# A change to a kernel

A Trainium2 kernel in raw Bass. Each change is traced through the code before it is run; then its result is given, and at the end why.

## The inputs

From the reference program:

~~~python
D_MODEL = 1024
BATCH = 1
SEQ = 256
DEPTH = 2
GRID_W = 64
MEM_LEN = 256
HEAD_DIM = 64
Q_BLOCK = 128
ROPE_THETA = 10000.0
LN_EPS = 1e-5
RMS_EPS = 1e-6
NA_HEADS = 4
NA_ROWS = 8
NA_COLS = 16
GQA_HEADS = 8
GQA_KV_HEADS = 2
GQA_GROUP = GQA_HEADS // GQA_KV_HEADS
MLA_HEADS = 4
MLA_Q_RANK = 256
MLA_KV_RANK = 128
MLA_NOPE = 64
MLA_ROPE = 32
MLA_V = 64
N_BRANCH = 3
A_WIDTH = NA_HEADS * HEAD_DIM
B_WIDTH = GQA_HEADS * HEAD_DIM
C_WIDTH = MLA_HEADS * MLA_V
IN_SPLITS = (A_WIDTH, A_WIDTH, A_WIDTH,
             B_WIDTH, GQA_KV_HEADS * HEAD_DIM, GQA_KV_HEADS * HEAD_DIM,
             MLA_Q_RANK, MLA_KV_RANK, MLA_ROPE,
             N_BRANCH * D_MODEL)
IN_COLS = sum(IN_SPLITS)
MEM_HEADS = 4
MEM_HEAD_DIM = D_MODEL // MEM_HEADS
D_FF = ((8 * D_MODEL // 3 + 127) // 128) * 128
N_EXPERTS = 8
TOP_K = 2
N_DENSE = (DEPTH + 1) // 2
N_MOE = DEPTH // 2
ALPHA = (2 * DEPTH) ** 0.25
BETA = (8 * DEPTH) ** -0.25
ATT_HEADS = D_MODEL // HEAD_DIM
MAX_REACH = 2048
def setup_inputs(seed=0):
    out = dict(first_inputs(seed))
    for name, value in second_inputs(seed + 1).items():
        if name != "x":
            out[name + "_2"] = value
    return out
def setup_inputs(seed=0):
    import zlib
    import numpy as np
    out = dict(_drawn_inputs(seed))
    spreads = {}
    factors = {'na_rpb': 2.83,
     'gqa_q_norm': 8.0,
     'gqa_k_norm': 8.0,
     'mla_q_norm': 4.377,
     'mla_kv_norm': 3.814,
     'ssm_a_re_2': 200.0,
     'ssm_glu_b_2': 8.0,
     'ssm_a_im_2': 30.76,
     'ssm_log_dt_2': 34.648,
     'ssm_b_re_2': 42.792,
     'ssm_b_im_2': 42.856,
     'ssm_c_re_2': 43.44,
     'ssm_c_im_2': 42.568}
    for name, (base, spread) in spreads.items():
        noise = np.random.default_rng([zlib.crc32(name.encode()), seed]).standard_normal(out[name].shape)
        drawn = base * np.exp(spread * noise) if base else spread * noise
        out[name] = jnp.asarray(drawn.astype(out[name].dtype))
    for name, factor in factors.items():
        out[name] = (out[name] * factor).astype(out[name].dtype)
    return out
~~~

## The kernel

This version passes the check below. Parts that the changes do not touch are left out, as marked.

~~~python
import itertools
from contextlib import ExitStack, contextmanager
import numpy as np
import concourse.bass as bass
from concourse import mybir
ALU = mybir.AluOpType
ACT = mybir.ActivationFunctionType
F32 = mybir.dt.float32
U32 = mybir.dt.uint32
AX = mybir.AxisListType
P = 128
T = 256
# ... lines 13 to 56 left out
QUAD = 32
N_GROUPS, GROUP, PASSES = 2, 4, 3
LIGHT, FEW = 2 * QUAD, 3 * QUAD
SLOTS, PUT_BLOCKS = 2 * P + 2 * QUAD, 4
# ... lines 61 to 63 left out
KEY = 8
# ... lines 65 to 94 left out
class Line:
    def __init__(self, eng, sems):
        self.eng, self.sems = eng, sems
        self.seen, self.reg, self.per = {}, None, {}
    def value(self, name, count):
        if self.reg is not None and self.per.get(name):
            return self.reg * self.per[name] + count
        return count
    def at(self, name, count):
        return self.sems(name), self.value(name, count)
    def next(self, name, k=1):
        self.seen[name] = self.seen.get(name, 0) + k
        return self.at(name, self.seen[name])
    def passed(self, name, k=1):
        self.seen[name] = self.seen.get(name, 0) + k
    @contextmanager
    def loop(self, n, per):
        before = dict(self.seen)
# ... lines 113 to 117 left out
        for k, v in self.seen.items():
            d = v - before.get(k, 0)
            if d:
                assert per.get(k, 0) == d, (k, d, per.get(k))
                self.seen[k] += (n - 1) * d
class Banks:
    def __init__(self, name, n, views, filled="banks_filled", uses=0):
        self.name, self.n, self.views, self.filled = name, n, views, filled
        self.next, self.uses = 0, [uses] * n
        self.order = list(range(n))
    def emptied(self, b):
        return f"{self.name}{b}_emptied"
def program(nc, d, out, stop=None):
    ctx = ExitStack()
    with ctx:
# ... lines 133 to 135 left out
        def sems(name):
            if name not in sem_table:
                sem_table[name] = ctx.enter_context(nc.semaphore(name))
            return sem_table[name]
# ... lines 140 to 142 left out
        big_flat = sb("big", [P, NT * EVEN_IN])
# ... lines 144 to 303 left out
        pair_mem = [ctx.enter_context(nc.psum_tensor(f"pair{i}", [P, NT, 512], F32)) for i in range(2)]
        bank_mem = [ctx.enter_context(nc.psum_tensor(f"bank{i}", [P, 512], F32)) for i in range(4)]
        pairs = Banks("pair", 2, pair_mem)
        banks = Banks("bank", 4, bank_mem)
# ... lines 308 to 331 left out
        def _(pe):
# ... lines 333 to 346 left out
            def begin(ring, name, late=False, b=None):
# ... lines 348 to 350 left out
                if ring.uses[b]:
                    pe.wait_ge(*L.at(ring.emptied(b), ring.uses[b]))
                ring.uses[b] += 1
                if not late:
                    filled[ring.filled] += 1
                jobs[name] = (ring, b, filled[ring.filled], ring.uses[b])
                return ring.views[b]
            def part_done(ins, name, part):
                ring, b, _, use = jobs[name]
                filled["banks_filled"] += 1
                jobs[part] = (ring, b, filled["banks_filled"], use)
# ... lines 362 to 369 left out
            def emptied(name):
                ring, b, _, use = jobs[name]
                return L.at(ring.emptied(b), use)
# ... lines 373 to 414 left out
            def product(name, lhsT, k_tiles, widths, group):
                tiles = weight_tiles(k_tiles, widths, group)
                outs = []
                for c, k0, nk, w, _ in tiles:
                    s = next_tile()
                    n_out = -(-w // 512)
                    if k0 == 0:
                        outs = [begin(pairs, (name, c * n_out + i)) for i in range(n_out)]
# ... lines 423 to 435 left out
            def entry(name, tname, src, widths, ready, in_halves=False):
                ahead, tiles, rows = {}, {}, set()
                for t, c in ((0, 0), (1, 0), (0, 1), (1, 1)) if in_halves else ((0, 0), (0, 1), (1, 0), (1, 1)):
# ... lines 439 to 443 left out
                    if c not in tiles:
# ... lines 445 to 447 left out
                        ahead[c] = begin(pairs, (name, c), late=True)
# ... lines 449 to 463 left out
                for c in range(2, len(widths)):
                    s, w = next_tile(), widths[c]
                    o = begin(pairs, (name, c))
# ... lines 467 to 472 left out
            def product_in_steps(name, lhsT, k_tiles, widths, per_step, copied=True):
                n = 0
                for c, k0, nk, w, _ in weight_tiles(k_tiles, widths, k_tiles):
                    s = next_tile()
                    o = begin(pairs, (name, c), late=True)
# ... lines 478 to 489 left out
            def product_T(name, rhs, nk, b=None, ready=lambda k: None):
                s = next_tile()
                o = begin(pairs, name, b=b)
# ... lines 493 to 501 left out
            def partial_product(outs, lhsT, nk, start, name=None):
                s = next_tile()
                for t in range(NT):
                    for k in range(nk):
# ... lines 506 to 510 left out
                        elif name is not None and k == nk - 1 and (t == NT - 1 or name[t] != name[t + 1]):
# ... lines 512 to 574 left out
            def unread_products(n, b=None):
                if b is None:
                    b = banks.order[banks.next % len(banks.order)]
                o = begin(banks, "unread", late=True, b=b)
                for _ in range(n):
                    ins = mm(o[:, 0:P], ident, ident, start=True, stop=True)
                ins.then_inc(sems(banks.emptied(b)), 1)
            pe.wait_ge(*L.next("ident_landed", 16))
            unread_products(7, 3)
# ... lines 584 to 611 left out
            def gate_seven(l, x, where):
# ... lines 613 to 618 left out
                for label, region in ((1, "Y"), (2, "W"), (5, "Z"), (6, "Y"), (4, "V"), (3, "Z"), (7, "Y")):
# ... lines 620 to 624 left out
                    elif label == 6:
                        pe.wait_ge(*L.next("gate_second_sum_ready"))
                        pe.wait_ge(*L.next("gate_first_kept"))
                    elif label == 4:
                        pe.wait_ge(*L.next("gate_fourth_sum_ready"))
                        pe.wait_ge(*L.next("gate_corner_added"))
                    elif label == 3:
                        pe.wait_ge(*L.next("gate_fifth_kept"))
                    elif label == 7:
# ... lines 634 to 670 left out
            def pair_values(branch, m, hh, j):
                if branch == "a":
                    at = A_V + (2 * m + hh) * HD
                elif branch == "b":
# ... lines 675 to 678 left out
            def mixer(l):
# ... lines 680 to 747 left out
                pairs.next = 0
                for i in range(PAIRS + 2):
                    filling[0] = (name, i)
                    if i < PAIRS:
# ... lines 752 to 757 left out
                        o = begin(pairs, (name, "score", i))
# ... lines 759 to 769 left out
                    if 1 <= i <= PAIRS:
                        pe.wait_ge(*L.next("prob_ready"))
                        o = begin(pairs, (name, "probT", i - 1))
# ... lines 773 to 835 left out
            def dense_ffn(name, tname):
                assert tiles_used[0] == first_ffn_tile
                outs, tiles = [], []
                for t in range(NT):
                    rows_T(tname, t, h_at, ready=(("half_row_ready",), ("normed",)))
                    for c in range(2):
                        if t == 0:
                            tiles.append(next_tile())
                            outs.append(begin(pairs, (name, "up", c), late=True))
                        s = tiles[c]
                        for i in range(2):
                            for part in range(2):
                                for k in range(KD):
                                    if (c, i, part) == (0, 0, 0) and k % 4 == 0:
                                        pe.wait_ge(*emptied((tname, t, k // 4)))
                                    at = k * 512 + part * 256 + i * P
                                    ins = mm(outs[c][:, i, part * T + t * P:part * T + (t + 1) * P],
# ... lines 853 to 859 left out
            def seven_products(name, half, sums, bufs, by_token=False, first=False, second=lambda: None):
                s = next_tile()
                o = begin(pairs, name, late=True)
# ... lines 863 to 901 left out
            def first_accumulators(name):
                first = begin(pairs, (name, "A"), late=True)
# ... lines 904 to 906 left out
            def other_accumulators(name):
                second = begin(pairs, (name, "B"), late=True)
# ... lines 909 to 914 left out
            def seven_rows(name, rows, sums, tokens_of, ready, each_row, last_sum=None):
                early, later = begin(pairs, (name, "A"), late=True), begin(pairs, (name, "B"), late=True)
# ... lines 917 to 922 left out
                for i in (1, 2, 5, 6, 3, 7, 4):
                    if i == 5:
                        pe.wait_ge(*L.next(ready))
                    elif i in (6, 3):
                        pe.wait_ge(*L.next("rows_kept"))
                    elif i == 7:
                        pe.wait_ge(*L.next("sixth_row_added"))
                    elif i == 4 and last_sum:
                        pe.wait_ge(*L.next(last_sum))
                    for r in range(4):
                        if i == 1:
                            pe.wait_ge(*each_row(r))
                        a11, a12, a21, a22 = [rows(2 * r + x, t) for t in range(NT) for x in range(2)]
                        s1, s2, s3, s4 = [tokens_of[:, x, r, :] for x in range(4)]
                        t1, t2, t4 = [t[:, r, :] for t in sums]
                        tokens, block = {1: (a11, lt[:, r, 0, :]), 2: (a12, lt[:, r, 1, :]), 3: (s4, rt[:, r, 1, :]),
                                         4: (a22, t4), 5: (s1, t1), 6: (s2, t2), 7: (s3, rt[:, r, 0, :])}[i]
# ... lines 940 to 944 left out
                    elif i == (4 if last_sum else 7):
                        slot_owed[0] = f"slot{right}_used"
            def dense_down(name):
# ... lines 948 to 950 left out
                def one(i, j, r):
                    v = weights[:, slots[j], 0:1024 * FEW_DOWN[j]].rearrange("p (r k n) -> p r k n", k=2, n=1024)
                    k = 2 * (sum(FEW_DOWN[:j]) // 2 + r)
                    a11, a12, a21, a22 = [hidT[:, k + x, t * P:(t + 1) * P] for t in range(NT) for x in range(2)]
                    s1, s2, s3, s4 = [d_tokens[j][:, x, r, :] for x in range(4)]
                    t1, t2, t4 = [t[:, r, :] for t in d_sums[j]]
                    tokens, block = {1: (a11, v[:, r, 0, 0:512]), 2: (a12, v[:, r, 1, 0:512]), 3: (s4, v[:, r, 1, 512:1024]),
                                     4: (a22, t4), 5: (s1, t1), 6: (s2, t2), 7: (s3, v[:, r, 0, 512:1024])}[i]
# ... lines 959 to 985 left out
                L.passed("rows_kept")
# ... lines 987 to 1031 left out
            def few_gather_all(g):
                for k in range(KD):
                    if k == KD // 2:
                        pe.wait_ge(*L.next("count_ready"))
                        largest = pe.value_load(most_i[0:1, 0:1], min_val=0, max_val=2 * KEY * T)
                    few_gather(g, k)
                return largest
            def few_put(g):
                pe.wait_ge(*L.next("gated_ready"))
                o = begin(pairs, ("few_put", g), late=True).rearrange("p t n -> p (t n)")
# ... lines 1042 to 1079 left out
            def few_pass(q, steps, pair, name=None):
# ... lines 1081 to 1088 left out
                elif q:
# ... lines 1090 to 1108 left out
            def few_unread(n):
                o = begin(pairs, "unread", late=True)
# ... lines 1111 to 1114 left out
            def few_down(g, passes):
                outs = {}
                for q in passes:
                    o = begin(banks if q == 1 else pairs, ("few_down", g, q), late=True)
# ... lines 1119 to 1132 left out
            def few_group(g):
                for c in range(HID_CHUNKS):
                    few_up(g, c)
                for passes in DOWN_TURNS[g]:
                    few_down(g, passes)
# ... lines 1138 to 1152 left out
            def few_last_sums_ended():
                few_unread(3)
                pe.wait_ge(*emptied(("few_down", 1, 2)))
                few_last_sum_ended(1)
                for i in range(2):
                    few_sum(1, 1, i)
# ... lines 1159 to 1167 left out
            def loop_experts(n, per, body):
                before = (filled["all_filled"], list(all_pairs.uses), list(all_banks.uses), all_tiles[0])
# ... lines 1170 to 1174 left out
                for ring, b in ((all_pairs, before[1]), (all_banks, before[2])):
                    for i in range(ring.n):
                        step = ring.uses[i] - b[i]
                        assert per[ring.emptied(i)] == step, (ring.name, i, step)
                        ring.uses[i] += more * step
                all_tiles[0] += more * (all_tiles[0] - before[3])
            def counts():
                c = {"banks_filled": filled["banks_filled"]}
                for ring in (pairs, banks):
                    c.update({ring.emptied(i): ring.uses[i] for i in range(ring.n)})
# ... lines 1185 to 1191 stand in the diff
                mm(o[:, 0:8], ones, over_second[:, 0, :], start=True, stop=False)
                end(mm(o[:, 0:8], ones, over_second[:, 1, :], start=False, stop=True))
                pe.wait_ge(*L.next("chosen_ready"))
                o = begin(banks, ("places",))
# ... lines 1196 to 1224 stand in the diff
                if l == 0:
                    dense_ffn(("ffn", 0), ("hT", "ffn", l))
                else:
                    pe.wait_ge(*L.next("router_landed", 16))
                    o = begin(pairs, ("router", l), late=True)
                    for t in range(NT):
                        if t:
                            unread_products(4)
                        rows_T(("hT", "ffn", l), t, h_at, ready=(("half_row_ready",), ("normed",)))
# ... lines 1234 to 1240 left out
            def even():
                banks.next = 0
                u_tile = next_tile()
                u = begin(pairs, ("eu",), late=True, b=0)
                unread_products(9, 0)
# ... lines 1246 to 1292 left out
                def inputs(b):
                    o = begin(pairs, ("Bu", b), b=1)
                    for part in range(2):
                        for i in range(2):
                            j = 2 * b + i
                            q0 = 32 * (j % 4)
                            ins = mm(o[:, i, part * T:(part + 1) * T], ssm_b[q0:q0 + 32, part, j // 4, :],
                                     e_uT[q0:q0 + 32, j // 4, :], start=True, stop=True, tile_position=(q0, 0))
                    end(ins)
                def outputs(b):
                    pe.wait_ge(*L.next("re_ready"))
                    pe.wait_ge(*L.next("im_ready"))
                    for part in range(2):
                        for i in range(2):
                            j = 2 * b + i
                            q0, f = 32 * (j % 4), j // 4
                            ins = mm(y[q0:q0 + 32, f // 2, f % 2 * T:(f % 2 + 1) * T], ssm_c[:, part, j, :],
                                     ssm_state[b % 2][:, part, i, :], start=(part == 0), stop=(part == 1),
# ... lines 1311 to 1320 left out
                y = begin(pairs, ("ssm_y",), late=True, b=0)
# ... lines 1322 to 1338 left out
                def turned(i):
                    o = begin(banks, ("eqkT", i))
                    for part in range(2):
                        for t in range(NT):
                            at = part * T + t * P
                            ins = mm_t(o[:, at:at + P], e_qk[:, t, part * D + i * P:part * D + (i + 1) * P], ident)
# ... lines 1345 to 1353 left out
                pairs.next = 1
                for i in range(n + 2):
                    filling[0] = ("e", min(i, n))
                    if i < n:
                        pe.wait_ge(*emptied(("eqkT", i)))
                        o = begin(pairs, ("es", i))
# ... lines 1360 to 1369 left out
                    if 1 <= i <= n:
                        pe.wait_ge(*L.next("prob_ready"))
                        o = begin(pairs, ("et", i - 1))
# ... lines 1373 to 1390 left out
                pairs.next = 0
                pe.wait_ge(*L.next("even_merged"))
                even_output()
            def even_output():
                name = ("eo",)
                early, later = begin(pairs, (name, "A"), late=True), begin(pairs, (name, "B"), late=True)
# ... lines 1397 to 1401 left out
                def one(i, r):
                    part, at = (0, r) if r < 2 else (1, r - 2)
                    lt, rt = [weights[:, slots[2 * part + c], 1024 * at:1024 * at + 1024].rearrange("p (k n) -> p k n", k=2)
                              for c in range(2)]
                    rows = (e_yT, e_attT)[part]
                    a11, a12, a21, a22 = [rows[:, 2 * at + x, t * P:(t + 1) * P] for t in range(NT) for x in range(2)]
                    s1, s2, s3, s4 = [eo_tokens[part][:, x, at, :] for x in range(4)]
                    t1, t2, t4 = [t[r // 2][:, r % 2, :] for t in eo_sums]
                    tokens, block = {1: (a11, lt[:, 0, :]), 2: (a12, lt[:, 1, :]), 3: (s4, rt[:, 1, :]),
                                     4: (a22, t4), 5: (s1, t1), 6: (s2, t2), 7: (s3, rt[:, 0, :])}[i]
# ... lines 1412 to 1416 left out
                for i in (1, 2, 5):
                    if i == 5:
                        pe.wait_ge(*L.next("eo_first_sums_ready"))
                    for r in range(2):
                        one(i, r)
                for i in (1, 2, 5):
                    if i == 5:
                        pe.wait_ge(*L.next("eo_sums_ready"))
                    for r in range(2, 6):
                        if i == 1 and r % 2 == 0:
                            pe.wait_ge(*L.next("att_gated"))
                        one(i, r)
# ... lines 1429 to 1434 stand in the diff
                    for r in range(6):
                        ins = one(i, r)
                        if i == 7 and r == 0:
                            ins.then_inc(sems(f"slot{slots[0]}_used"), 1)
                        elif i == 7 and r == 1:
                            ins.then_inc(sems(f"slot{slots[1]}_used"), 1)
                        elif i == 7 and r == 2:
                            ins.then_inc(sems(f"slot{slots[2]}_used"), 1)
                        elif i == 4 and r == 0:
                            ins.then_inc(sems(f"slot{slots[3]}_used"), 1)
            def odd():
                pairs.next = 0
# ... lines 1447 to 1467 left out
                for c in range(2):
                    both, third = begin(pairs, ("do", c), late=True), begin(banks, ("do", c, "third"), late=True)
                    first, second, last = both[:, 0, :], both[:, 1, :], begin(banks, ("do", c, "last"), late=True)
                    seventh = begin(banks, ("do", c, "seventh"), late=True)[:, 0:256] if c else last[:, 0:256]
                    outs = {1: first[:, 0:256], 2: first[:, 256:512], 6: second[:, 0:256], 5: second[:, 256:512],
                            3: third[:, 0:256], 7: seventh, 4: last[:, 256:512]}
                    for i, job in ((1, ()), (2, ()), (6, ()), (5, ()), (3, ("third",)),
# ... lines 1475 to 1477 left out
                    def one(i, half):
                        tile = weights[:, slots[half], :].rearrange("p (k n) -> p k n", n=512)
                        t1, t2, t4 = do_tile_sums[half]
                        for k in range(4):
                            k1, k2 = 8 * half + k, 8 * half + 4 + k
                            a11, a12, a22 = odd_T[:, k1, 0:P], odd_T[:, k2, 0:P], odd_T[:, k2, P:T]
                            s1, s2, s3, s4 = [do_sums[half][x][:, k, :] for x in range(4)]
                            tokens, block = {1: (a11, tile[:, k, 0:256]), 2: (a12, tile[:, 4 + k, 0:256]),
                                             3: (s4, tile[:, 4 + k, 256:512]), 4: (a22, t4[:, k, :]),
                                             5: (s1, t1[:, k, :]), 6: (s2, t2[:, k, :]), 7: (s3, tile[:, k, 256:512])}[i]
# ... lines 1488 to 1490 left out
                    if c == 0:
                        for half in range(2):
                            slots.append(next_tile())
                            for i in (1, 2, 6, 5, 3, 7, 4):
# ... lines 1495 to 1501 left out
                                elif i == 4:
# ... lines 1503 to 1532 left out
            def emptied(name):
                ring, b, _, use = jobs[name]
                return L.at(ring.emptied(b), use)
# ... lines 1536 to 1539 left out
        def _(ve):
# ... lines 1541 to 1543 left out
            def link(ins):
                ins.then_inc(sems("vector_step"), 1)
                ve.wait_ge(*L.next("vector_step"))
# ... lines 1547 to 1586 left out
            def row_norm(t, g, b, halves=False):
# ... lines 1588 to 1599 left out
                L.passed("normed")
            def rows_normed():
                ve.wait_ge(*L.at("normed", L.seen["normed"]))
            def layer_norm():
                for t in range(NT):
# ... lines 1605 to 1611 left out
                    L.passed("normed")
# ... lines 1613 to 1622 left out
            def pre_row(t, g):
# ... lines 1624 to 1628 left out
                L.passed("normed")
# ... lines 1630 to 1643 left out
            def heads_scaled(name, m):
# ... lines 1645 to 1649 left out
                L.passed("prob_ready")
            def mixer(l):
# ... lines 1652 to 1746 left out
                def gate_add(x, t, c, kept, part):
                    ks = 4 * x + 2 * c
                    a, b = [v.rearrange("p (i n) -> p i n", n=P) for v in (gate_kept[:, kept, :], part)]
                    return ve.tensor_tensor(gT[:, ks:ks + 2, t * P:(t + 1) * P], a, b, ALU.add)
                def corner(x):
# ... lines 1752 to 1755 left out
                    L.passed("gate_corner_added")
# ... lines 1757 to 1768 left out
                def gate_work(i):
# ... lines 1770 to 1773 left out
                    elif i == 1:
                        fourth_sum(1)
                        corner(1)
                    elif i == 2:
# ... lines 1778 to 1783 left out
                    elif i == 3:
# ... lines 1785 to 1790 left out
                    elif i == 4:
# ... lines 1792 to 1796 left out
                    elif i == 5:
# ... lines 1798 to 1800 left out
                def merges(where):
                    for (kind, _, *branch), half in ended_in.get(where, ()):
# ... lines 1803 to 1822 left out
                for i in range(PAIRS + 2):
# ... lines 1824 to 1838 left out
                    if 1 <= i <= PAIRS:
# ... lines 1840 to 1850 left out
                        L.passed("prob_ready")
# ... lines 1852 to 1863 left out
                a11, a12, a21, a22 = [rows[:, :, x, t * P:(t + 1) * P] for t in range(NT) for x in range(2)]
                s1, s2, s3, s4 = [wo_tokens[:, i, :, :] for i in range(4)]
                link(ve.tensor_tensor(s1, a21, a22, ALU.add))
                link(ve.tensor_tensor(s2, s1, a11, ALU.subtract))
                ve.tensor_tensor(s3, a11, a21, ALU.subtract)
                ve.tensor_tensor(s4, a12, s2, ALU.subtract).then_inc(sems("wo_sums_ready"), 1)
                L.passed("wo_sums_ready")
                weight_sums(wo_tile, wo_sums, 3).then_inc(sems("wo_last_sum"), 1)
                L.passed("wo_last_sum")
# ... lines 1873 to 1888 left out
            def cross(l):
# ... lines 1890 to 1893 left out
                def summed(src):
                    sums_of_tokens(src, mem_sums).then_inc(sems("token_sums_ready"), 1)
                    L.passed("token_sums_ready")
# ... lines 1897 to 1909 left out
                def token_sums_of(m):
                    a11, a12, a21, a22 = [yT[:, 2 * m + x, t * P:(t + 1) * P] for t in range(NT) for x in range(2)]
                    s1, s2, s3, s4 = [xo_tokens[:, i, m, :] for i in range(4)]
                    link(ve.tensor_tensor(s1, a21, a22, ALU.add))
                    link(ve.tensor_tensor(s2, s1, a11, ALU.subtract))
                    ve.tensor_tensor(s3, a11, a21, ALU.subtract)
                    return ve.tensor_tensor(s4, a12, s2, ALU.subtract)
                def store(name, m):
# ... lines 1918 to 1920 left out
                    if m == MEM_HEADS - 1:
                        ins.then_inc(sems("xo_sums_ready"), 1)
                        L.passed("xo_sums_ready")
# ... lines 1924 to 1940 left out
            def route():
# ... lines 1942 to 1952 left out
                L.passed("over_second_ready")
# ... lines 1954 to 1970 left out
                ve.scalar_tensor_tensor(count_key[:, :], o[:, 0:8], float(KEY), iota8, ALU.mult, ALU.subtract).then_inc(free, 1)
# ... lines 1972 to 1974 left out
                link(ve.tensor_scalar(most[:, :], ranked[:, 4:5], float(KEY * (FEW - LIGHT)), ranked[:, 0:1], ALU.add, ALU.max))
# ... lines 1976 to 2005 left out
            def picks(g):
                for t in range(NT):
                    at = rank_place[:, t, :].rearrange("p (x g y) -> p g x y", x=2, g=2)[:, g, :, :]
                    first, third = pick[:, t, 0:2 * P], pick[:, t, 2 * P:SLOTS]
# ... lines 2010 to 2013 left out
                    ve.tensor_tensor(third.rearrange("p (y n) -> p y n", y=2),
                                     bc(const[:, C_TIME + 1 + LIGHT:C_TIME + 1 + FEW], 1, [P, 2, QUAD]),
                                     bc(at[:, 0, :], 2, [P, 2, QUAD]), ALU.is_equal).then_inc(sems("picks_ready"), 1)
                ve.wait_ge(*L.next("picks_ready", NT))
            def gated_picks(g):
                for t in range(NT):
# ... lines 2020 to 2023 left out
                    third = pick[:, t, 2 * P:SLOTS].rearrange("p (y n) -> p y n", y=2)
                    for copy_of in range(2):
# ... lines 2026 to 2029 left out
                        ins = ve.tensor_tensor(o, third, bc(at[:, 0, :], 2, [P, 2, QUAD]), ALU.mult)
                ins.then_inc(sems("gated_ready"), 1)
                L.passed("gated_ready")
# ... lines 2033 to 2052 left out
            def few_group(g):
                if g == 0:
                    few_put(0)
                    ve.wait_ge(*emptied(("few_put", 0)))
                    picks(1)
                    gated_picks(1)
                for c in range(HID_CHUNKS):
                    for q in range(PASSES):
                        w = P if q == 1 else 2 * P
                        ve.wait_ge(*L.next("few_silu_done"))
                        ve.wait_ge(*filled(("few_up", g, c, q)))
                        o, free = bank(("few_up", g, c, q))
                        ve.tensor_tensor(few_hid[:, c % 2, PASS_HID[q]:PASS_HID[q] + w],
                                         few_silu[:, (PASSES * c + q) % 4, 0:w], o[:, w:2 * w], ALU.mult).then_inc(free, 1)
                        ve.wait_ge(*emptied(("few_up", g, c, q)))
                        ins = few_turned(c, q)
                        if q == PASSES - 1:
                            ins.then_inc(sems("hidden_turned"), 1)
                            L.passed("hidden_turned")
                        if q == 1 and g == 0 and 1 <= c <= KD:
                            few_gathered(1, c - 1)
                        if q == 1 and (g, c) == (0, PUT_CHUNK):
                            few_put(1)
                        if q == 1 and g == 1 and c in SUM_CHUNKS:
                            few_sum(0, *divmod(SUM_CHUNKS.index(c), 2))
                copy(("few_down", g, 0), few_y[0], lambda o: o.rearrange("p t n -> p (t n)"))
                copy(("few_down", g, 1), few_y[1][:, 0:512], lambda o: o[:, :])
                if g == 0:
                    copy(("few_down", g, 2), few_y[2], lambda o: o.rearrange("p t n -> p (t n)"))
                else:
                    ve.wait_ge(*filled(("few_down_half", g)))
                    o, free = bank(("few_down", g, 2))
                    ve.tensor_copy(few_y[2][:, 0:512], o[:, 0, :]).then_inc(sems("last_half_ready"), 1)
                    few_sum(1, 0, 0)
                    L.passed("last_half_ready")
                    ve.wait_ge(*filled(("few_down", g, 2)))
                    ve.tensor_copy(few_y[2][:, 512:D], o[:, 1, :]).then_inc(free, 1)
# ... lines 2090 to 2101 left out
            def moe(row):
# ... lines 2103 to 2112 left out
                largest = ve.value_load(most_i[0:1, 0:1], min_val=0, max_val=2 * KEY * T)
                start = dict(L.seen)
                with ve.If(largest > KEY * FEW):
# ... lines 2116 to 2120 left out
                    for i in range(2):
                        ring, b, _, _ = jobs[("ffn", 1), "down", i]
                        ve.wait_ge(*L.at(ring.emptied(b), ring.uses[b]))
# ... lines 2124 to 2131 left out
                L.seen = dict(start)
                with ve.Else():
                    few_group(0)
                    few_group(1)
# ... lines 2136 to 2139 left out
                    for name, n in IN_FEW_STEPS.items():
                        assert L.seen[name] - start.get(name, 0) == n
# ... lines 2142 to 2159 left out
            def sums_of_tokens(src, dst):
                a11, a12, a21, a22 = [src[:, 4 * j:4 * j + 4, t * P:(t + 1) * P] for t in range(NT) for j in range(2)]
                s1, s2, s3, s4 = dst
                link(ve.tensor_tensor(s1, a21, a22, ALU.add))
                link(ve.tensor_tensor(s2, s1, a11, ALU.subtract))
                ve.tensor_tensor(s3, a11, a21, ALU.subtract)
                return ve.tensor_tensor(s4, a12, s2, ALU.subtract)
# ... lines 2167 to 2199 left out
            def crossed_chunk(name, c):
# ... lines 2201 to 2217 left out
                L.passed("gate_summed")
# ... lines 2219 to 2229 left out
            def sums_of_down(j):
# ... lines 2231 to 2238 left out
                a11, a12, a21, a22 = [a[:, :, x, t * P:(t + 1) * P] for t in range(NT) for x in range(2)]
                s1, s2, s3, s4 = [d_tokens[j][:, i, :, :] for i in range(4)]
                ve.tensor_tensor(s1, a21, a22, ALU.add)
                link(ve.tensor_tensor(t1, b12, b11, ALU.subtract))
                ve.tensor_tensor(s2, s1, a11, ALU.subtract)
                ve.tensor_tensor(b12, b22, b12, ALU.subtract)
                ve.tensor_tensor(s3, a11, a21, ALU.subtract)
                link(ve.tensor_tensor(t2, b22, t1, ALU.subtract))
                ve.tensor_tensor(s4, a12, s2, ALU.subtract)
                ve.tensor_tensor(t4, b21, t2, ALU.subtract).then_inc(sems("down_sums_ready"), 1)
                L.passed("down_sums_ready")
            def dense_ffn(name):
# ... lines 2251 to 2253 left out
                L.passed("token_sums_ready")
# ... lines 2255 to 2270 left out
            def rows_added_in_turn(name, par, alpha, halves=False):
# ... lines 2272 to 2274 left out
                def add(t, c, src, scale=1.0):
                    part = h[:, t, 512 * c:512 * c + 512]
                    return ve.scalar_tensor_tensor(part, part, scale, src, ALU.mult, ALU.add)
# ... lines 2278 to 2304 left out
            def rows_added(name, par, alpha=1.0):
                def part(t, c):
                    return h[:, t, 512 * c:512 * c + 512]
                def add(t, c, src, done=link, scale=1.0):
                    done(ve.scalar_tensor_tensor(part(t, c), part(t, c), scale, src, ALU.mult, ALU.add))
# ... lines 2310 to 2321 left out
                ve.bn_stats(stats[:, 0, 0, :], part(0, 0))
# ... lines 2323 to 2329 left out
                link(ve.bn_stats(stats[:, 0, 1, :], part(0, 1)))
# ... lines 2331 to 2335 left out
                ve.bn_stats(stats[:, 1, 1, :], part(1, 1))
# ... lines 2337 to 2339 left out
                link(ve.bn_stats(stats[:, 1, 0, :], part(1, 0)))
                row_norm(1, *par)
                rows_normed()
            def ffn(l):
# ... lines 2344 to 2347 left out
                else:
                    after = norm_slot()
                    def row(t, between=lambda: None):
                        row_norm(t, *after)
# ... lines 2352 to 2359 left out
            def even():
# ... lines 2361 to 2393 left out
                ve.tensor_tensor(y(0, 1), y(0, 1), early[:, 1, :], ALU.add).then_inc(early_free, 1)
                ve.wait_ge(*emptied((name, "A")))
                link(measured(0, 1))
                normed(0)
                ve.wait_ge(*filled((name, 7)))
                link(ve.tensor_tensor(y(1, 1), k5, later[:, 0, :], ALU.add))
                ve.tensor_copy(y(1, 0), later[:, 0, :])
                link(measured(1, 1))
                ve.wait_ge(*filled((name, 4)))
                ve.tensor_tensor(y(1, 0), y(1, 0), later[:, 1, :], ALU.add).then_inc(later_free, 1)
# ... lines 2404 to 2415 stand in the diff
                part = min(third, 1)
                tiles = []
                for c in range(2):
                    n = first_odd_tile - 4 + 2 * part + c
                    ve.wait_ge(*L.at(f"slot{n % NSLOT}_landed", 16 * (n // NSLOT + 1)))
                    at = 2048 * (third == 2)
                    tiles.append(weights[:, n % NSLOT, at:at + 2048].rearrange("p (r k n) -> p r k n", k=2, n=512))
                b11, b12, b21, b22 = [tiles[c][:, :, k, :] for k in range(2) for c in range(2)]
                t1, t2, t4 = [t[third] for t in eo_sums]
                o, a, b = ((t1, b12, b11), (b12, b22, b12), (t2, b22, t1), (t4, b21, t2))[i]
                return ve.tensor_tensor(o, a, b, ALU.subtract)
# ... lines 2427 to 2432 left out
            def attention():
# ... lines 2434 to 2439 left out
                for i in range(n + 2):
# ... lines 2441 to 2452 left out
                    if 1 <= i <= n:
# ... lines 2454 to 2459 left out
                                p = e_prob[m % 2][:, hh, a:z]
                                ins = ve.tensor_scalar(p, p, e_rec[:, m % 2, hh, t:t + 1], None, ALU.mult)
                        ins.then_inc(sems("prob_ready"), 1)
                        L.passed("prob_ready")
                    if i + 2 < n:
                        turned(i + 2)
                    if i >= 2:
                        copy(("eo_T", i - 2), e_attT[:, i - 2, :], lambda o: o[:, 0:T])
                    if i == 2:
                        ve.wait_ge(*L.next("glu_sigmoid"))
# ... lines 2470 to 2488 stand in the diff
                L.passed("eo_last_sum")
            def tt(o, a, b, op):
                link(ve.tensor_tensor(o, a, b, op))
            def ts(o, a, s1, op1, s2=None, op2=ALU.bypass):
                link(ve.tensor_scalar(o, a, s1, s2, op1, op2))
            def ssm_params():
                ve.wait_ge(*L.next("ssm_par_landed", 16))
                a_re, a_im = ssm_par[:, 0, :], ssm_par[:, 1, :]
                dt, re, im, rho, tau, k, sn, cs, lr, li, den, cr, ci, x, y2, th = ssm_v
# ... lines 2498 to 2589 left out
            def odd():
# ... lines 2591 to 2600 left out
                L.passed("token_sums_ready")
# ... lines 2602 to 2647 left out
                for c in range(2):
                    k1, k5, x, y, u3, last_part = [spare[:, i, :] for i in range(6)]
                    o, free = bank(("do", c))
                    third, third_free = bank(("do", c, "third"))
# ... lines 2652 to 2664 left out
                    link(ve.tensor_tensor(y_part(0, c, 1), y, third[:, 0:256], ALU.add))
# ... lines 2666 to 2714 left out
        def _(act):
# ... lines 2716 to 2724 left out
            def streamed(where):
                for product in ended_in.get(where, ()):
# ... lines 2727 to 2819 left out
            def mixer(l):
# ... lines 2821 to 2854 left out
                def gate_work_ahead(i):
                    if i == 2:
                        keep(1, 4)
                    elif i == 3:
                        keep(2, 6)
                    elif i == 4:
                        keep(3, 5)
                def gate_work(i):
                    if i == 0:
                        plain(0, 0)
                    elif i == 1:
# ... lines 2866 to 2869 left out
                    elif i == 2:
                        keep(2, 1)
                        keep(2, 5)
                    elif i == 3:
# ... lines 2874 to 2876 left out
                    elif i == 4:
# ... lines 2878 to 2880 left out
                    elif i == 5:
# ... lines 2882 to 2885 left out
                    elif i == 6:
                        plain(5, 0)
                    elif i == 7:
# ... lines 2889 to 2943 left out
            for l in range(DEPTH):
# ... lines 2945 to 2963 left out
                if on(f"ffn{l}"):
# ... lines 2965 to 2969 left out
                    else:
# ... lines 2971 to 2973 left out
                        largest = act.value_load(most_i[0:1, 0:1], min_val=0, max_val=2 * KEY * T)
                        with act.If(largest > KEY * FEW):
                            with L.loop(N_EXPERTS, PER_EXPERT):
                                ffn_body(("ffn", l))
                        with act.Else():
# ... lines 2979 to 2986 left out
            if on("even"):
# ... lines 2988 to 3031 left out
                for b in range(SSM_TILES // 2):
                    for name, c, t in ended_in.get(("scan", b), ()):
# ... lines 3034 to 3041 left out
                def gates_out(where):
                    for name, j in ended_in.get(where, ()):
# ... lines 3044 to 3077 left out
            if on("odd"):
# ... lines 3079 to 3091 left out
                for c in range(2):
# ... lines 3093 to 3095 left out
                    for i, part, label in ((0, o[:, 0, 0:256], 1), (1, o[:, 1, 256:512], 5)):
                        act.wait_ge(*filled(("do", c, 2 if label == 1 else 5)))
                        act.activation(spare[:, i, :], part, ACT.Copy).then_inc(sems("do_kept"), 1)
# ... lines 3099 to 3106 left out
        def _(gp):
# ... lines 3108 to 3113 left out
            def norm_params():
# ... lines 3115 to 3118 left out
                elif n >= 2:
# ... lines 3120 to 3196 left out
        def _(sp):
# ... lines 3198 to 3263 left out
            for l in range(DEPTH):
# ... lines 3265 to 3285 left out
                if on(f"ffn{l}"):
# ... lines 3287 to 3289 left out
                    else:
# ... lines 3291 to 3295 left out
                        largest = sp.value_load(most_i[0:1, 0:1], min_val=0, max_val=2 * KEY * T)
                        with sp.If(largest > KEY * FEW):
# ... lines 3298 to 3304 left out
                        with sp.Else():
# ... lines 3306 to 3332 left out
    out, at = np.empty((P, k // P * n), w.dtype), 0
# ... lines 3334 to 3362 left out
    for at, rot in ((C_COSB, HD), (C_COSC, ROPE_C)):
# ... lines 3364 to 3462 left out
~~~

## The check

Each version is built for the chip and then run in the instruction-level simulator with its race detector on. The run must end, and the outputs must be finite and agree with the reference within bounds. A version can fail by a data race, a semaphore race, a deadlock, NaN or inf, wrong values, a read of memory that it has not written, or a refusal by the build. The simulator fills memory that was never written with NaN and refuses most reads of bytes that still belong to an earlier tile.

## Change 1, to the kernel above

~~~diff
--- before.py
+++ after.py
@@ -1185,7 +1185,7 @@
                 return c
             def moe():
                 pe.wait_ge(*L.next("const_landed", 16))
-                unread_products(6)
+                unread_products(2)
                 upper = const[:, C_UPPER:C_UPPER + P]
                 pe.wait_ge(*L.next("over_second_ready"))
                 o = begin(banks, ("counts",))
@@ -1196,29 +1196,30 @@
                 mm(o[:, 0:8], upper, chosen[:, 0, :], start=True, stop=True)
                 mm(o[:, 8:16], ones, chosen[:, 0, :], start=True, stop=False)
                 end(mm(o[:, 8:16], upper, chosen[:, 1, :], start=False, stop=True))
-                unread_products(6)
+                unread_products(10)
                 largest = few_gather_all(0)
                 start = counts()
+                seen, uses = dict(L.seen), [list(ring.uses) for ring in (pairs, banks)]
                 pairs.next = banks.next = 0
-                with pe.If(largest > KEY * FEW):
+                with pe.If(largest <= KEY * FEW):
+                    few_group(0)
+                    few_group(1)
+                    few_last_sums_ended()
+                after, L.seen = L.seen, seen
+                with pe.Else():
                     for s in range(ALL_SLOTS):
                         pe.sem_inc(sems(f"all{s}_used"), 1)
-                    for ring in (pairs, banks):
+                    for ring, used in zip((pairs, banks), uses):
                         for i in range(ring.n):
-                            pe.wait_ge(*L.at(ring.emptied(i), ring.uses[i]))
-                    seen = dict(L.seen)
+                            pe.wait_ge(*L.at(ring.emptied(i), used[i]))
                     loop_experts(N_EXPERTS, PER_EXPERT, lambda: ffn_body(("ffn", 1)))
                     for i in range(2):
                         ring, b, _, _ = jobs[("ffn", 1), "down", i]
                         pe.wait_ge(*L.at(ring.emptied(b), ring.uses[b]))
-                    L.seen = seen
                     for s in range(NSLOT):
                         pe.sem_inc(sems(f"few{s}_used"), few_uses(tiles_used[0], s))
                     pe.sem_inc(sems("banks_filled"), IN_FEW["banks_filled"])
-                with pe.Else():
-                    few_group(0)
-                    few_group(1)
-                    few_last_sums_ended()
+                L.seen = after
                 assert {k: v - start[k] for k, v in counts().items()} == IN_FEW, {k: v - start[k] for k, v in counts().items()}
                 pairs.next = banks.next = 0
             def ffn(l):
@@ -1429,6 +1430,8 @@
                 for i in (6, 3, 7, 4):
                     if i in (6, 3):
                         pe.wait_ge(*L.next("rows_kept"))
+                        if i == 6:
+                            pe.wait_ge(*L.next("eo_sixth_sum"))
                     elif i == 7:
                         pe.wait_ge(*L.next("sixth_row_added"))
                         pe.wait_ge(*L.next("eo_last_sum"))
@@ -2404,12 +2407,13 @@
                 ve.wait_ge(*emptied((name, "B")))
                 link(measured(1, 0))
                 normed(1)
-            def eo_rows(part):
+            def eo_rows(part, half):
                 rows = (e_yT, e_attT)[part].rearrange("p (r x) t -> p r x t", x=2)
                 a11, a12, a21, a22 = [rows[:, :, x, t * P:(t + 1) * P] for t in range(NT) for x in range(2)]
                 s1, s2, s3, s4 = [eo_tokens[part][:, i, :, :] for i in range(4)]
-                link(ve.tensor_tensor(s1, a21, a22, ALU.add))
-                link(ve.tensor_tensor(s2, s1, a11, ALU.subtract))
+                if half == 0:
+                    link(ve.tensor_tensor(s1, a21, a22, ALU.add))
+                    return ve.tensor_tensor(s2, s1, a11, ALU.subtract)
                 ve.tensor_tensor(s3, a11, a21, ALU.subtract)
                 return ve.tensor_tensor(s4, a12, s2, ALU.subtract)
             def eo_weights(i, third):
@@ -2470,19 +2474,32 @@
                         link(ve.tensor_tensor(e_yT, e_yT, e_sig, ALU.mult))
                         ve.tensor_tensor(e_yT, e_yT, e_gsT, ALU.mult).then_inc(sems("even_merged"), 1)
                         ve.wait_ge(*L.next("even_merged"))
-                    for step in {3: ((0, 0),), 4: ((2, 0),), 5: ((1, 0),), 6: ((0, 1), (0, 2)), 7: ((2, 1), (1, 1)),
-                                 8: ((2, 2), (1, 2))}.get(i, ()):
-                        link(eo_weights(*step))
-                eo_rows(0).then_inc(sems("eo_first_sums_ready"), 1)
-                L.passed("eo_first_sums_ready")
+                    elif i == 3:
+                        link(eo_rows(0, 0))
+                    elif i == 4:
+                        link(eo_rows(0, 1))
+                    elif i == 5:
+                        eo_weights(0, 0).then_inc(sems("eo_first_sums_ready"), 1)
+                        L.passed("eo_first_sums_ready")
+                    elif i == 6:
+                        link(eo_weights(0, 1))
+                    elif i == 8:
+                        link(eo_weights(0, 2))
                 ve.wait_ge(*emptied(("eo_T", n - 1)))
                 for half in range(2):
                     ve.wait_ge(*L.next("gates_silu"))
                     a = e_attT[:, 4 * half:4 * half + 4, :]
                     ve.tensor_tensor(a, a, e_gT[:, 4 * half:4 * half + 4, :], ALU.mult).then_inc(sems("att_gated"), 1)
                 ve.wait_ge(*L.next("att_gated", 2))
-                eo_rows(1).then_inc(sems("eo_sums_ready"), 1)
+                link(eo_rows(1, 0))
+                eo_rows(1, 1).then_inc(sems("eo_sums_ready"), 1)
                 L.passed("eo_sums_ready")
+                for third in range(3):
+                    ins = eo_weights(2, third)
+                ins.then_inc(sems("eo_sixth_sum"), 1)
+                for third in range(3):
+                    eo_weights(1, third)
+                ve.wait_ge(*L.next("eo_sixth_sum"))
                 for third in range(3):
                     ins = eo_weights(3, third)
                 ins.then_inc(sems("eo_last_sum"), 1)
~~~

### Trace

1. Hunks in order.
   - `moe()` on PE: the first dummy run goes 6 -> 2 products and the second 6 -> 10. It touches the current bank and its `emptied` semaphore.
   - `moe()` branches: the condition is inverted, the few path is traced first and the all-experts path second. New snapshots are `uses` and `after`; `seen` is now taken before the branch.
   - `even_output` on PE: before label 6 there is an extra wait on the new semaphore `eo_sixth_sum`.
   - `eo_rows(part, half)`: half 0 makes s1, s2; half 1 makes s3, s4.
   - VE `attention()`: part 0 token sums move to trips 3 and 4, t1 to trips 5, 6, 8. t2, the in-place b12 and t4 come after `eo_sums_ready`.

2. Dummy products. `unread_products(n)` calls `begin` once, runs n matmuls into `o[:, 0:P]`, and attaches one increment of `sems(banks.emptied(b))` to the last. Both 2 and 10 are above zero, so `ins` exists and the use count stays one. Each has `start=True, stop=True`, and matmuls complete in program order by the Trainium skill's TensorE page. The counts used by `counts()` are unchanged.

3. Branch sense. Before, `largest > KEY * FEW` took the experts loop. Now `largest <= KEY * FEW` takes the few path, with the loop in `Else`. VE, ACT and SP still test `>`, which is complementary on integers, so all engines choose the same side. Only Python assignment stands between `If` and `Else`.

4. Does the all path still wait for the right counts? Tracing `few_group` first advances `ring.uses`. The waits now read `used[i]` from `uses`, copied with `list(ring.uses)` before the branch. `zip((pairs, banks), uses)` keeps the order. The old waits used the same numbers, because `ring.uses` had not yet moved.

5. Line state. `seen = dict(L.seen)` is a copy; few-path calls mutate the original object. `after, L.seen = L.seen, seen` evaluates the right side first, so the all path starts from pre-branch counts. `L.seen = after` then leaves the few counts, as the old code did by tracing few last. The `banks_filled` compensation is a constant from `IN_FEW`.

6. `few_uses(tiles_used[0], s)` now runs after `few_group` was traced. Does `few_group` advance `tiles_used[0]`? The lines of `few_up`, `few_down`, `next_tile` and `few_uses` are left out. If it did advance, the compensation on `few{s}_used` could be off, but only in the all-experts branch, when that branch runs. The printed lines do not settle it. The loop's own state is separate: `loop_experts` reads `all_pairs`, `all_banks`, `all_tiles` and `all_filled`.

7. The final assertion compares `counts()` minus `start` with `IN_FEW`. `pairs` and `banks` uses move only through the few path, and `filled["banks_filled"]` likewise. The jobs dictionary holds absolute counts under names; ("ffn", 1) "down" is filled by `ffn_body` before `jobs[...]` is read. The order swap does not alter these.

8. VE trips. The merged `e_yT` is produced at i == 2 and `ve.wait_ge(*L.next("even_merged"))` closes it.
   - i = 3: s1 = a21 + a22, linked; s2 = s1 - a11, returned and linked by the caller.
   - i = 4: s3, then s4 = a12 - s2, linked. s2 is already waited for.
   - i = 5: t1[0] = b12 - b11, incrementing `eo_first_sums_ready`.
   - i = 6: t1[1], linked. i = 7: nothing. i = 8: t1[2], linked.

   The old table also reached i = 8, so the loop has that trip. Here t1[0] has no link of its own, but the link at i = 6 waits on a later VE instruction, and VE is a strict FIFO engine.

9. PE first round: labels 1, 2, then the wait `eo_first_sums_ready`, then label 5 with r = 0, 1. It reads s1 of part 0 and t1[0] (`t[r // 2]` = index 0). s1 was waited for at trip 3 and t1[0] carries the increment. Both are written before label 5 reads.

10. PE second round: r = 2..5, part 1. Label 5 reads s1 of part 1 and t1[1], t1[2]. `link(eo_rows(1, 0))` precedes `eo_rows(1, 1)`, whose s4 increments `eo_sums_ready`. t1[1] and t1[2] were linked at 6 and 8. The inputs `e_attT` are gated and waited for by `att_gated` twice. The s2 read by s4 is linked, so that hazard is absent.

11. Label 6 reads s2 and t2 for all six r. t2 used to be covered by `eo_sums_ready`; it is now later. Three `eo_weights(2, third)` run with the third incrementing `eo_sixth_sum`; PE waits for 1 at `if i == 6`, before the r loop. Operands are b22, untouched, and t1, linked. The first two t2 writes precede the third on the FIFO. Covered.

12. In-place b12 = b22 - b12. Could it overwrite b12 before a reader? Readers are t1 on VE (trips 5, 6, 8) and label 7 on PE, which wants the new value. The t1[2] read ended at its link; t2 does not read b12. Label 5 reads t1, labels 1 and 2 read the left tile, and label 3 reads `rt` row 1, which is b22. No PE read meets the write.

13. t4 = b21 - t2. The same-engine read-after-write needs a semaphore by the Trainium skill's VectorE page, and `ve.wait_ge(*L.next("eo_sixth_sum"))` supplies it, value 1. The last t4 increments `eo_last_sum`; PE waits for it at label 7, after b12 has been written earlier on the same queue. Label 4 follows with t4. One increment serves two waiters at value 1, with no clear, so a semaphore race has no footing.

14. Deadlock? PE at label 6 waits on VE; VE between `eo_sums_ready` and `eo_last_sum` waits only for landed slots and its own increment. Those slots are released at label 7 or 4, after `eo_last_sum`. Every slot's landing was already awaited at trips 5 and 6 (parts 0 and 1), so the repeated `L.at` waits return at once. No cycle.

15. Slot release: `slot{slots[0]}_used` fires at label 7, r = 0. The last VE reads of b21 and b22 end by `eo_last_sum`, which PE passes first. A refill cannot overtake them.

16. Operand legality and bytes: the new calls use the same views and dtypes as before. The write moved earlier is `eo_tokens[0]`, at trips 3 and 4 instead of after the loop. Whether those bytes share storage with an attention buffer stands in the left-out allocations; no printed line shows an overlap. One new semaphore is added, and the total in use is not printed.

17. Weighing. No printed line yields a fault. The riskiest new access is label 6's read of t2, closed by `pe.wait_ge(*L.next("eo_sixth_sum"))`; next is t4's read of t2, closed by VE's own wait. The remaining doubts are the hidden home of `eo_tokens[0]` and `tiles_used[0]` in the all-experts branch. The forecast is that the version passes.

Verdict before the run: it passes the check (chance of passing: 82 in 100).

### Result

The version passed the check.

## Why change 1 passed

A near version failed with a data race:

~~~text
RaceCondition: Single-core race (core 0)
READ(big) without proper synchronization with prior op WRITE(big) which is DVE instruction #2386, but this READ is only synchronized with DVE instructions through #2383.
Prior Instruction I-12610 : DVE TensorTensor wait:S[slot1_landed]>=224 out=[dt.float32@big_set+7168:[[10240, 128], [1, 1024]]] in=[dt.float32@weights_set+4608:[[24576, 128], [1024, 2], [1, 512]], dt.float32@big_set+6144:[[10240, 128], [1, 1024]]] op=AluOpType.subtract 
[cut]
~~~

From that version to this one:

~~~diff
--- before.py
+++ after.py
@@ -2475,4 +2475,5 @@
                         ve.tensor_tensor(e_yT, e_yT, e_gsT, ALU.mult).then_inc(sems("even_merged"), 1)
                         ve.wait_ge(*L.next("even_merged"))
+                    elif i == 3:
                         link(eo_rows(0, 0))
                     elif i == 4:
@@ -2497,7 +2498,7 @@
                     ins = eo_weights(2, third)
                 ins.then_inc(sems("eo_sixth_sum"), 1)
-                L.passed("eo_sixth_sum")
                 for third in range(3):
                     eo_weights(1, third)
+                ve.wait_ge(*L.next("eo_sixth_sum"))
                 for third in range(3):
                     ins = eo_weights(3, third)
~~~

The easiest place to break is VE's tail in `attention()`. There `eo_weights(2, third)` writes t2, and `eo_weights(3, third)` reads it as `(t4, b21, t2)` on the same engine. `ve.wait_ge(*L.next("eo_sixth_sum"))` stands between them and waits on the increment that the third t2 instruction carries.

The near version had only `L.passed("eo_sixth_sum")`, which advances the count and emits no wait. Its message names a prior DVE subtract with output `big_set+7168`, inputs `weights_set+4608` and `big_set+6144`. One weight input and one `big` input, taken at row 1 of slot 1 (4096 + 512), fit `b22 - t1` into t2. The reader is cut off; it is likely t4 of the same third. Synchronisation "through #2383" with the write at #2386 fits s2 (linked), then s3, s4 and t2[0], if the numbers run consecutively.

The Trainium skill's VectorE page says of two consecutive DVE ops that the DRAIN does not make a same-engine read-after-write safe; the deciding rule here is the race detector's, that program order on VectorE does not either. The message enforces it. PE's label 6 read has its own wait, `pe.wait_ge(*L.next("eo_sixth_sum"))`, in both versions.

The other edit moves `link(eo_rows(0, 0))` from trip 2 to trip 3; the message does not involve it.

On a chip. No chip run of this version is shown, and a pass in the simulator leaves that open.

The trace in hindsight. The forecast was right. Step 13 decided it: t4 reads t2 on the same engine, and VE's own `eo_sixth_sum` wait closes that. The near version's failure fits exactly this pair. Step 17 ranked PE's label 6 read above it, though the wait removed in the near version was VE's.

Step 6 (`few_uses`, `next_tile`) and step 16 (the home of `eo_tokens[0]`) rest on left-out lines, and step 8 infers trip 8 from the old table. The pass settles step 16 for the checker, and the build accepted the added semaphore. It does not settle step 6: no printed line shows that the all-experts branch ran.

To carry over. When VectorE work is reordered so that one instruction's output feeds a later one on the same engine, look between them for a real wait on the increment of the producer or of a later compute instruction of that engine, or for an explicit drain; a bookkeeping call such as `L.passed` emits none, and another engine's wait on that semaphore does not help by itself.
